# A change to a kernel

A Trainium2 kernel in raw Bass. Each change is traced through the code before it is run; then its result is given, and at the end why.

## The inputs

From the reference program:

~~~python
D_MODEL = 2048
BATCH = 1
SEQ = 512
DEPTH = 1
D_MIX = D_MODEL
D_ATTN = D_MIX // 2
D_CONV = D_MIX - D_ATTN
ATTN_HEAD_DIM = 64
ATTN_VALUE_DIM = 2 * ATTN_HEAD_DIM
N_ATTN_HEADS = D_ATTN // ATTN_VALUE_DIM
QK_COLS = N_ATTN_HEADS * 2 * ATTN_HEAD_DIM
V_COLS = N_ATTN_HEADS * ATTN_VALUE_DIM
GLU_COLS = 2 * D_CONV
D_IN_PROJ = 2 * QK_COLS + V_COLS + GLU_COLS
CONV_WIDTH = 31
QUERY_BLOCK = 128
REL_BUCKETS = 32
REL_MAX_EXACT = REL_BUCKETS // 2
REL_MAX_DISTANCE = 128
PEER_HEADS = 8
PEER_N_KEYS = 128
PEER_N_EXPERTS = PEER_N_KEYS * PEER_N_KEYS
PEER_KEY_DIM = 256
PEER_HALF_DIM = PEER_KEY_DIM // 2
PEER_TOPK = 16
PEER_TOKEN_BLOCK = 128
LN_EPS = 1e-5
DEEPNORM_ALPHA = (2.0 * DEPTH) ** 0.25
DEEPNORM_BETA = (8.0 * DEPTH) ** -0.25
kernel_name = "hybrid_diffattn_conformer_peer_deepnorm"
_drawn_inputs = setup_inputs
def setup_inputs(seed: int = 0) -> dict:
    key = jax.random.key(seed)
    ks = jax.random.split(key, 24)
    f32 = jnp.float32
    nrm = lambda k, shape: jax.random.normal(k, shape, f32)
    L = DEPTH
    return {
        "x": nrm(ks[0], (BATCH, SEQ, D_MODEL)),
        "w_in": nrm(ks[1], (L, D_MODEL, D_IN_PROJ)) * D_MODEL ** -0.5,
        "b_glu": 0.02 * nrm(ks[2], (L, GLU_COLS)),
        "conv_w": nrm(ks[3], (L, CONV_WIDTH, D_CONV)) * CONV_WIDTH ** -0.5,
        "conv_b": 0.02 * nrm(ks[4], (L, D_CONV)),
        "conv_ln_g": 1.0 + 0.02 * nrm(ks[5], (L, D_CONV)),
        "conv_ln_b": 0.02 * nrm(ks[6], (L, D_CONV)),
        "lambda_q1": 0.1 * nrm(ks[7], (L, ATTN_HEAD_DIM)),
        "lambda_k1": 0.1 * nrm(ks[8], (L, ATTN_HEAD_DIM)),
        "lambda_q2": 0.1 * nrm(ks[9], (L, ATTN_HEAD_DIM)),
        "lambda_k2": 0.1 * nrm(ks[10], (L, ATTN_HEAD_DIM)),
        "subln_g": 1.0 + 0.02 * nrm(ks[11], (L, ATTN_VALUE_DIM)),
        "rel_bias": 0.1 * nrm(ks[12], (REL_BUCKETS, N_ATTN_HEADS)),
        "w_out": nrm(ks[13], (L, D_MIX, D_MODEL)) * (D_MIX ** -0.5) * DEEPNORM_BETA,
        "ln1_g": 1.0 + 0.02 * nrm(ks[14], (L, D_MODEL)),
        "ln1_b": 0.02 * nrm(ks[15], (L, D_MODEL)),
        "peer_wq": nrm(ks[16], (L, D_MODEL, PEER_HEADS * PEER_KEY_DIM)) * D_MODEL ** -0.5,
        "peer_keys": nrm(ks[17], (L, PEER_HEADS, 2, PEER_N_KEYS, PEER_HALF_DIM)) * PEER_HALF_DIM ** -0.5,
        "peer_u": nrm(ks[18], (L, PEER_N_EXPERTS, D_MODEL)) * D_MODEL ** -0.5,
        "peer_v": nrm(ks[19], (L, PEER_N_EXPERTS, D_MODEL)) * DEEPNORM_BETA,
        "ln2_g": 1.0 + 0.02 * nrm(ks[20], (L, D_MODEL)),
        "ln2_b": 0.02 * nrm(ks[21], (L, D_MODEL)),
    }
def setup_inputs(seed=0):
    import zlib
    import numpy as np
    out = dict(_drawn_inputs(seed))
    spreads = {}
    factors = {'b_glu': 2.91,
     'conv_ln_g': 2.832,
     'conv_ln_b': 3.117,
     'lambda_q2': 3.453,
     'lambda_k2': 5.172,
     'ln2_g': 8.247,
     'ln2_b': 7.945,
     'lambda_q1': 3.561,
     'lambda_k1': 4.627,
     'subln_g': 2.932}
    for name, (base, spread) in spreads.items():
        noise = np.random.default_rng([zlib.crc32(name.encode()), seed]).standard_normal(out[name].shape)
        drawn = base * np.exp(spread * noise) if base else spread * noise
        out[name] = __import__('jax').numpy.asarray(drawn.astype(out[name].dtype))
    for name, factor in factors.items():
        out[name] = (out[name] * factor).astype(out[name].dtype)
    return out
~~~

## The kernel

This version passes the check below. Parts that the changes do not touch are left out, as marked.

~~~python
import math
from contextlib import ExitStack, contextmanager
import numpy as np
import concourse.bass as bass
from concourse import mybir
from concourse.alu_op_type import AluOpType as ALU
F32 = mybir.dt.float32
F32R = mybir.dt.float32r
BF16 = mybir.dt.bfloat16
U32 = mybir.dt.uint32
ACT = mybir.ActivationFunctionType
AX_X = mybir.AxisListType.X
P = 128
T = 512
TT = T // P
D = 2048
KT = D // P
CB = 512
HEADS = 8
DH = 64
DC = 1024
CT = DC // P
TAPS = 31
BUCKETS = 32
MAX_EXACT = BUCKETS // 2
MAX_DISTANCE = 128
PH = 8
NK = 128
TOPK = 16
HC = 2 * PH
EPS = 1e-5
ALPHA = 2.0 ** 0.25
LAMBDA_INIT = 0.8 - 0.6 * math.exp(-0.3 * 0)
MASKED = -1.0e30
TAKEN = -3.0e38
QK_COLS = HEADS * 2 * DH
V_COL0 = 2 * QK_COLS
GLU_COL0 = V_COL0 + HEADS * 2 * DH
PIECES = 4
LOADS = KT // PIECES
B_QK, B_V, B_OUT, B_WQ, BLOCKS = 4, 8, 10, 14, 18
GROUPS = NK // PIECES
ROUTE_CHUNKS = 6
GATE_CHUNKS = 4
QUADS = P // 4 // GATE_CHUNKS
STORE_CHUNKS = 4
AHEAD = TT * (ROUTE_CHUNKS + GATE_CHUNKS) + STORE_CHUNKS
AHEAD_GROUPS = AHEAD // PIECES
BV = 640
SPAN = T + P - 1
def bucket_ranges():
    out = [[] for _ in range(BUCKETS)]
    for n in range(T):
        b = n
        if n >= MAX_EXACT:
            b = MAX_EXACT + int(math.log(n / MAX_EXACT) / math.log(MAX_DISTANCE / MAX_EXACT) * (BUCKETS - MAX_EXACT))
            b = min(b, BUCKETS - 1)
        out[b].append(n)
    return [(o[0], o[-1]) if o else None for o in out]
class Steps:
    def __init__(self, eng, sem, start=0):
        self.eng, self.sem, self.total = eng, sem, start
    def __call__(self, ins):
        self.total = self.total + 1
        return ins.then_inc(self.sem, 1)
    def wait(self, behind=0):
        self.eng.wait_ge(self.sem, self.total - behind)
    @contextmanager
    def loop(self, start, end, per):
        before = self.total
        with self.eng.Fori(start, end) as i:
            self.total = before + (i - start) * per
            yield i
        self.total = before + (end - start) * per
def layer(nc, x, w_in, b_glu, conv_w, conv_b, conv_ln_g, conv_ln_b, lq1, lk1, lq2, lk2, subln_g,
          rel_bias, w_out, ln1_g, ln1_b, peer_wq, peer_keys, peer_u, peer_v, ln2_g, ln2_b, out):
    bias_rows = nc.dram_tensor("bias_rows", [HEADS, BV], F32, kind="Internal")
    gates = nc.dram_tensor("gates", [NK, NK, T], F32, kind="Internal")
    acts = nc.dram_tensor("acts", [NK, NK, T], F32, kind="Internal")
    scores_d = nc.dram_tensor("scores", [TT, P, HC * NK], F32, kind="Internal")
    resid = nc.dram_tensor("resid", [TT, P, D], F32, kind="Internal")
    top = [16512]
    def place(name, shape, dt, at=None):
        size = int(np.prod(shape[1:])) * {F32: 4, F32R: 4, BF16: 2, U32: 4}[dt]
        if at is None:
            at = top[0]
            top[0] += (size + 31) // 32 * 32
        return nc.alloc_sbuf_tensor_at(name, shape, dt, offset=at), at, at + size
    def fixed(name, shape, dt):
        return place(name, shape, dt)[0]
    actT = fixed("actT", [P, 2, KT, T], F32R)
    raw, RAW, _ = place("raw", [P, 2, PIECES, CB], F32)
    hl, HL, _ = place("hl", [P, PIECES, 2, CB], F32R)
    acc, ACC, _ = place("acc", [P, TT, D], F32)
    ident = fixed("ident", [P, P], F32)
    ones = fixed("ones", [P, P], F32)
# ... lines 97 to 112 left out
    X = top[0]
    END = 229344
    def region(name, shape, dt, at):
        h, _, end = place(name, shape, dt, at)
        assert end <= END, (name, end - END)
        return h, (end + 31) // 32 * 32
    xrow, _ = region("xrow", [P, TT, D], F32, ACC)
# ... lines 120 to 155 left out
    gbuf, e_ = region("gbuf", [P, NK, P], F32, X)
# ... lines 157 to 160 left out
    raw_v, e_ = region("raw_v", [P, 2, PIECES, CB], F32, X)
    gb2, _ = region("gb2", [P, 2, D], F32, X)
    hl_v, e_ = region("hl_v", [P, PIECES, 2, CB], F32R, e_)
# ... lines 164 to 168 left out
    with ctx:
        psum = ctx.enter_context(nc.psum_tensor("psum", [P, 8, CB], F32))
        def sem(name):
            return ctx.enter_context(nc.semaphore(name))
# ... lines 173 to 245 left out
        g_mm = sem("g_mm")
        g_ev = sem("g_ev")
        g_out = [sem(f"g_out{r}") for r in range(4)]
# ... lines 249 to 253 left out
        res_in = sem("res_in")
# ... lines 255 to 259 left out
        ut_lo = sem("ut_lo")
# ... lines 261 to 269 left out
        RT_STEPS = 136
        PARAMS = 11 * 16
        PRODUCTS = ((0, 0), (0, 1), (1, 0))
        def wait_bank(eng, b, c):
            if c < 3:
                eng.wait_ge(bank_done, b * 3 + (c + 1))
            else:
                eng.wait_ge(piece_used, b * KT + (KT + PIECES))
        block = ctx.enter_context(nc.Block())
        @block.sync
        def _(sp):
            for tt in range(TT):
                sp.dma_start(xrow[:, tt, :], x[0, tt * P:(tt + 1) * P, :]).then_inc(x_in[tt], 16)
            def load(n, slot, w, row, col, dst=raw):
                if not (isinstance(n, int) and n < 2):
                    sp.wait_ge(piece_lo, n * PIECES - PIECES)
                src = w[0, bass.ds(row, PIECES * P), bass.ds(col, CB)]
                sp.dma_start(dst[:, slot, :, :], src.rearrange("(j p) c -> p j c", p=P)).then_inc(raw_in[slot], 16)
            def load_block(b, w, col, r0=0):
                for r in range(r0, LOADS):
                    load(b * LOADS + r, r % 2, w, r * PIECES * P, col)
# ... lines 291 to 297 left out
            sp.dma_start(sub_g[:, :], subln_g.rearrange("a p -> p a")).then_inc(par_in, 16)
            for n, v in enumerate((lq1, lk1, lq2, lk2)):
                sp.dma_start(lam_in[:, n, :], bass.AP(v.tensor, v.offset, [[0, P], [1, DH]])).then_inc(par_in, 16)
            sp.dma_start(rel_t[:, :], rel_bias.rearrange("b h -> h b"), allow_slow_non_contiguous=True).then_inc(par_in, 16)
            load(1, 1, w_in, PIECES * P, glu_col[0])
            sp.wait_ge(bv_built, 1)
            sp.dma_start(bias_rows.ap(), bv[:, :]).then_inc(bias_out, 16)
            load_block(0, w_in, glu_col[0], 2)
            for b in range(1, B_QK):
                load_block(b, w_in, glu_col[b])
            sp.wait_ge(bias_out, 16)
            def load_bias(h, slot):
                sp.dma_start(bias_t[:, slot, :],
                             bass.AP(bias_rows, h * BV, [[1, P], [1, T]])).then_inc(bias_in[slot], 16)
# ... lines 312 to 320 left out
            for tt in range(TT):
                sp.dma_start(acc[:, tt, :], x[0, tt * P:(tt + 1) * P, :]).then_inc(x_again, 16)
            with sp.Fori(0, HEADS // 2 - 1) as i:
                for hh in range(2):
                    sp.wait_ge(at_add, i * 8 + (4 * hh + 4))
                    load_bias(i * 2 + (hh + 2), hh)
            sp.wait_ge(at_pv, HEADS * TT + 2)
            for n, v in enumerate((ln1_g, ln1_b)):
                sp.dma_start(gb1[:, n, :], bass.AP(v.tensor, v.offset, [[0, P], [1, D]])).then_inc(gb_in, 16)
            load_block(B_OUT, w_out, 0, 2)
# ... lines 331 to 336 left out
            for tt in range(TT):
                sp.wait_ge(acc_ok, tt + 1)
                sp.dma_start(resid.ap()[tt], acc[:, tt, :]).then_inc(res_st, 16)
            for tt in range(TT):
                sp.wait_ge(sc_ok, 4 * tt + 4)
                sp.dma_start(scores_d.ap()[tt], sc_all[:, tt, :]).then_inc(sc_st, 16)
            sp.wait_ge(sc_st, TT * 16)
            def load_scores(tt):
                sp.dma_start(sc[:, :, :].rearrange("p h n -> p (h n)"), scores_d.ap()[tt]).then_inc(sc_in, 16)
            def load_u(n, slot):
                if not (isinstance(n, int) and n < 2):
                    sp.wait_ge(ut_ps, n * 4 - 4)
                sp.dma_start(u_in[:, slot, :], peer_u[0, bass.ds(n * P, P), :]).then_inc(u_ld[slot], 16)
            def store_acts(n, slot):
                sp.wait_ge(gelu_ok, n + 3)
                sp.dma_start(acts.ap()[bass.ds(n, 1), :, :].rearrange("a j t -> j (a t)"), act_o[:, slot, :]
                             ).then_inc(act_st[slot], 16)
            def load_weights(m, c):
                sp.wait_ge(w_made, m + 1)
                sp.dma_start(gate_in[:, c, :], gates.ap()[bass.ds(m, 1), :, :].rearrange("a j t -> j (a t)")
                             ).then_inc(g_ld[c], 16)
                sp.wait_ge(w_lo, m + 1)
                sp.wait_ge(act_st[c % 2], (m - (c % 2)) * 8 + 32)
                sp.dma_start(act_in[:, c, :], acts.ap()[bass.ds(m, 1), :, :].rearrange("a j t -> j (a t)")
                             ).then_inc(act_ld[c], 16)
            def load_v(g, c):
                load((g + BLOCKS) * LOADS + c, c % 2, peer_v, g * (PIECES * P), c * CB, raw_v)
            for s in range(2):
                sp.sem_inc(act_st[s], 16)
            sp.wait_ge(piece_lo, BLOCKS * KT)
            load_u(0, 0)
            load_u(1, 1)
            load_scores(0)
            n0 = 0
            for tt in range(TT):
                with sp.Fori(0, ROUTE_CHUNKS // 2) as i:
                    for c in range(2):
                        load_u(i * 2 + (n0 + c + 2), c)
                        store_acts(i * 2 + (n0 + c), c)
                n0 += ROUTE_CHUNKS
                if tt + 1 < TT:
                    sp.wait_ge(rt, RT_STEPS * (tt + 1))
                    load_scores(tt + 1)
                with sp.Fori(0, GATE_CHUNKS // 2) as i:
                    for c in range(2):
                        load_u(i * 2 + (n0 + c + 2), c)
                        store_acts(i * 2 + (n0 + c), c)
                n0 += GATE_CHUNKS
                sp.wait_ge(g_ev, 32 * (tt + 1) + 2)
                for r in range(4):
                    i4 = slice(r * NK // 4, (r + 1) * NK // 4)
                    sp.dma_start(gates.ap().rearrange("i j t -> j i t")[:, i4, tt * P:(tt + 1) * P],
                                 gbuf[:, i4, :]).then_inc(g_out[r], 16)
            sp.wait_ge(g_mm, T + 8)
            for tt in range(TT):
                sp.dma_start(acc[:, tt, :], resid.ap()[tt]).then_inc(res_in, 16)
            with sp.Fori(0, STORE_CHUNKS // 2) as i:
                for c in range(2):
                    load_u(i * 2 + (n0 + c + 2), c)
                    store_acts(i * 2 + (n0 + c), c)
            n0 += STORE_CHUNKS
            assert n0 == AHEAD
            for r in range(4):
                sp.wait_ge(g_out[r], TT * 16)
            for c in range(4):
                load_weights(c, c)
            load_v(0, 0)
            load_v(0, 1)
            def group_loads(g, with_u, last_u, last):
                for c in range(4):
                    if c < 2:
                        load_v(g, c + 2)
                    elif not last:
                        load_v(g + 1, c - 2)
                    if not last:
                        load_weights(g * 4 + (4 + c), c)
                    n = g * 4 + (AHEAD + c)
                    if with_u:
                        if not (last_u and c >= 2):
                            load_u(n + 2, c % 2)
                        store_acts(n, c % 2)
            with sp.Fori(0, GROUPS - AHEAD_GROUPS - 1) as g:
                group_loads(g, True, False, False)
            group_loads(GROUPS - AHEAD_GROUPS - 1, True, True, False)
            with sp.Fori(GROUPS - AHEAD_GROUPS, GROUPS - 1) as g:
                group_loads(g, False, False, False)
            group_loads(GROUPS - 1, False, False, True)
            sp.wait_ge(piece_lo, (BLOCKS + GROUPS) * KT)
            for n, v in enumerate((ln2_g, ln2_b)):
                sp.dma_start(gb2[:, n, :], bass.AP(v.tensor, v.offset, [[0, P], [1, D]])).then_inc(ln2_in, 16)
            for tt in range(TT):
                sp.wait_ge(ln_y, TT + tt + 1)
                sp.dma_start(out[0, tt * P:(tt + 1) * P, :], acc[:, tt, :]).then_inc(y_out, 16)
            sp.wait_ge(y_out, TT * 16)
            for s in range(2):
                sp.wait_ge(act_st[s], NK // 2 * 16 + 16)
        @block.gpsimd
        def _(pool):
# ... lines 435 to 448 left out
            pool.wait_ge(consts, 8)
            def lows(p, k0, k1, raw=raw, hl=hl):
                for k in range(k0, k1):
                    slot = k % PIECES
                    pool.wait_ge(piece_hi, p + (k + 1))
                    nc.gpsimd.tensor_tensor(hl[:, slot, 1, :], raw[:, k // PIECES % 2, slot, :],
                                            hl[:, slot, 0, :].bitcast(F32), ALU.subtract).then_inc(piece_lo, 1)
            lows(0, 0, PIECES)
            with pool.Fori(0, B_OUT) as b:
                lows(b * KT, PIECES, KT + PIECES)
            for ct in range(CT):
                pool.wait_ge(cl_hi, ct + 1)
# ... lines 461 to 463 left out
            with pool.Fori(0, HEADS) as h:
                pool.wait_ge(at_log, h * TT + 4)
                for m in range(2):
                    nc.gpsimd.tensor_tensor(qz[:, m, :], qk[:, bass.ds(h, 1), :].rearrange("p a t -> p (a t)"),
                                            bass.AP(map_scale, m, [[2, P], [0, T]]), ALU.mult).then_inc(qz_ok, 1)
            with pool.Fori(B_OUT, BLOCKS - 1) as b:
                lows(b * KT, PIECES, KT + PIECES)
            lows((BLOCKS - 1) * KT, PIECES, KT)
            def u_low(n, kq):
                pool.wait_ge(ut_raw, n * 4 + (kq + 3))
                nc.gpsimd.tensor_tensor(utT[:, kq, 1, :, :], ut_raw_s[:, kq % 2, :, :],
                                        utT[:, kq, 0, :, :].bitcast(F32), ALU.subtract).then_inc(ut_lo, 1)
            with pool.Fori(0, AHEAD) as n:
                for kq in range(4):
                    u_low(n, kq)
            def weight_lows(n, c):
                pool.wait_ge(w_hi, n + 1)
                nc.gpsimd.tensor_tensor(w_hl[:, c, 1, :], act_in[:, c, :], w_hl[:, c, 0, :].bitcast(F32),
                                        ALU.subtract).then_inc(w_lo, 1)
            pool.sem_inc(w_lo, 4)
            lows(BLOCKS * KT, 0, PIECES, raw_v, hl_v)
            for c in range(4):
                weight_lows(c, c)
            with pool.Fori(0, GROUPS - 1) as g:
                lows((g + BLOCKS) * KT, PIECES, KT + PIECES, raw_v, hl_v)
                for c in range(4):
                    weight_lows(g * 4 + (4 + c), c)
            lows((BLOCKS + GROUPS - 1) * KT, PIECES, KT, raw_v, hl_v)
        @block.scalar
        def _(act):
            def highs(p, load0, k0, k1, raw=raw, hl=hl):
                for k in range(k0, k1):
                    slot, rs = k % PIECES, k // PIECES % 2
                    if slot == 0:
                        act.wait_ge(raw_in[rs], load0 * 32 + 16 * (k // PIECES // 2 + 1))
                    act.wait_ge(piece_used, p + (k + 1))
                    nc.scalar.activation(hl[:, slot, 0, :], raw[:, rs, slot, :], ACT.Copy).then_inc(piece_hi, 1)
            def block_highs(b, k0=PIECES, k1=KT + PIECES, raw=raw, hl=hl):
                highs(b * KT, b, k0, k1, raw, hl)
            act.sem_inc(sig_ok, 4)
            act.sem_inc(at_o, 1)
            act.sem_inc(qk_ok, 8)
            act.sem_inc(qp_ok, 8)
            act.sem_inc(g_ev, 2)
            act.sem_inc(gelu_ok, 2)
            block_highs(0, 0, PIECES)
            act.wait_ge(chan_t, 1)
            nc.scalar.activation(chan[:, :, :], psum[:, 7, 0:CT * (TAPS + 5)].rearrange("p (c r) -> p c r", c=CT),
                                 ACT.Copy).then_inc(chan_ok, 1)
            def transposed_highs(base):
                for u in range(TT * 4):
                    tt, kq = u // 4, u % 4
                    act.wait_ge(tr_ps, base + u + 1)
                    nc.scalar.activation(actT[:, 0, 4 * kq:4 * kq + 4, tt * P:(tt + 1) * P],
                                         psum[:, u % 4, :].rearrange("p (k t) -> p k t", k=4),
                                         ACT.Copy).then_inc(tr_hi, 1)
# ... lines 520 to 523 left out
            with act.Fori(0, 2) as j:
                block_highs(j * 2)
                act.wait_ge(glu_ok, j * 4 + 4)
                for c in range(4):
                    wait_bank(act, j * 2, c)
                    nc.scalar.activation(sig[:, c, :], psum[:, c, :], ACT.Sigmoid,
                                         bias=chan[:, bass.ds(j * 4 + c, 1), TAPS + 4:TAPS + 5].rearrange("p a b -> p (a b)")
                                         ).then_inc(sig_ok, 1)
                block_highs(j * 2 + 1)
            with act.Fori(0, 2) as i:
                for half in range(2):
                    block_highs(i * 2 + (B_QK + half))
                    for c in range(4):
                        wait_bank(act, i * 2 + (B_QK + half), c)
# ... lines 538 to 544 left out
            for half in range(2):
                block_highs(B_V + half)
                if half == 0:
                    for c in range(4):
# ... lines 549 to 564 left out
            def exps(s, t):
                act.wait_ge(at_max, s + 1)
                for m in range(2):
                    e = ex[:, t % 2, m, 0:(t + 1) * P]
                    nc.scalar.activation(e, e, ACT.Exp, bias=neg_max[:, t % 2, m:m + 1],
                                         accum_out=esum[:, t % 2, m:m + 1]).then_inc(at_exp, 1)
            def keep_head(h):
                act.wait_ge(at_pv, h * TT + (TT + 2))
                act.wait_ge(at_o, h + 1)
                o = qk[:, bass.ds(h, 1), :].rearrange("p a t -> p (a t)")
                nc.scalar.activation(o, psum[:, 6, :], ACT.Copy)
                for t in range(TT):
                    last = nc.scalar.activation(junk[:, t, :], psum[:, 6, t * P:(t + 1) * P], ACT.Square,
                                                accum_out=ms[:, bass.ds(h * TT + t, 1)])
                last.then_inc(at_o, 1)
            def attention_heads(h, last):
                for k in range(2 * TT):
                    s, t = h * TT + k, k % TT
                    if not (last and k == 2 * TT - 1):
                        exps(s + 1, (t + 1) % TT)
                    act.wait_ge(at_tr, s + 2)
                    act.wait_ge(at_pv, s + 1)
                    nc.scalar.activation(pT[:, t % 2, 0:(t + 1) * P], psum[:, 4 + t % 2, 0:(t + 1) * P],
                                         ACT.Copy).then_inc(at_pt, 1)
                    if k == TT:
                        keep_head(h)
                keep_head(h + 1)
# ... lines 592 to 606 left out
            for tt in range(TT):
                nc.scalar.activation(acc[:, tt, :], acc[:, tt, :], ACT.Copy, scale=ALPHA).then_inc(acc_ok, 1)
            for r in range(4):
                act.wait_ge(keys_t, r + 1)
                nc.scalar.activation(keysT[:, 4 * r:4 * r + 4, :], psum[:, 4 + r, :].rearrange("p (k n) -> p k n", k=4),
                                     ACT.Copy).then_inc(keys_ok, 1)
            for b in range(B_WQ, BLOCKS):
                half = b % 2
                block_highs(b, PIECES, KT + PIECES if b + 1 < BLOCKS else KT)
                for c in range(4):
                    wait_bank(act, b, c)
                    nc.scalar.activation(qp[:, 4 * (b - B_WQ) + c, :], psum[:, 4 * half + c, :], ACT.Copy).then_inc(qp_ok, 1)
            act.wait_ge(res_st, TT * 16)
            for tt in range(TT):
                for r in range(4):
                    act.wait_ge(sc_ps, 4 * tt + r + 1)
                    nc.scalar.activation(sc_all[:, tt, 4 * r * NK:4 * (r + 1) * NK],
                                         psum[:, 4 * (tt % 2) + r, :], ACT.Copy).then_inc(sc_ok, 1)
            def u_high(n, kq, keep_raw):
                squares = psum[:, 4 + kq % 2, :].rearrange("p (k e) -> p k e", k=4)
                act.wait_ge(ut_ps, n * 4 + (kq + 1))
                act.wait_ge(ut_used, n * 4 + (kq + 1))
                nc.scalar.activation(utT[:, kq, 0, :, :], squares, ACT.Copy).then_inc(ut_hi, 1)
                if keep_raw:
                    act.wait_ge(ut_lo, n * 4 + (kq + 1))
                    nc.scalar.activation(ut_raw_s[:, kq % 2, :, :], squares, ACT.Copy).then_inc(ut_raw, 1)
            def gelu(n, c):
                act.wait_ge(ut_used, n * 4 + 8)
                act.wait_ge(act_st[c % 2], (n - (c % 2)) * 8 + 16)
                nc.scalar.activation(act_o[:, c % 2, :], psum[:, 6 + c % 2, :], ACT.Gelu).then_inc(gelu_ok, 1)
            def weight_highs(m, c):
                act.wait_ge(w_made, m + 5)
                if not (isinstance(m, int) and m < 4):
                    act.wait_ge(piece_used, m * 4 - 3 * c + (BLOCKS * KT - 16 + 12 + 1 + PIECES))
                nc.scalar.activation(w_hl[:, c, 0, :], act_in[:, c, :], ACT.Copy).then_inc(w_hi, 1)
            def keep_gates(quad, tt, b):
                act.wait_ge(g_mm, quad * 4 + (tt * P + 12))
                nc.scalar.activation(gbuf[:, :, bass.ds(quad * 4, 4)].rearrange("p i t -> p t i"),
                                     psum[:, b, :].rearrange("p (t i) -> p t i", t=4), ACT.Copy).then_inc(g_ev, 1)
            u_high(0, 0, True)
            u_high(0, 1, True)
            def plain_chunks(n0, count, last):
                def pair(i, end):
                    for c in range(2):
                        n = i * 2 + (n0 + c)
                        u_high(n, 2, True)
                        u_high(n, 3, True)
                        for kq in range(2):
                            u_high(n + 1, kq, not (end and c))
                        gelu(n, c)
                if last:
                    with act.Fori(0, count // 2 - 1) as i:
                        pair(i, False)
                    pair(count // 2 - 1, True)
                else:
                    with act.Fori(0, count // 2) as i:
                        pair(i, False)
            n0 = 0
            for tt in range(TT):
                plain_chunks(n0, ROUTE_CHUNKS - 2, False)
                act.wait_ge(rt, RT_STEPS * tt + 123)
                nc.scalar.activation(ij[:, 2, :], ij[:, 2, :], ACT.Exp).then_inc(g_exp, 1)
                plain_chunks(n0 + ROUTE_CHUNKS - 2, 2, False)
                n0 += ROUTE_CHUNKS
                if tt:
                    for r in range(4):
                        act.wait_ge(g_out[r], 16 * tt)
                with act.Fori(0, GATE_CHUNKS // 2) as i:
                    for c in range(2):
                        n = i * 2 + (n0 + c)
                        for part in range(4):
                            for b in range(2):
                                keep_gates(i * (2 * QUADS) + (c * QUADS + 2 * part + b), tt, b)
                            if part < 2:
                                u_high(n, 2 + part, True)
                            if part == 2:
                                gelu(n, c)
                        u_high(n + 1, 0, True)
                        u_high(n + 1, 1, True)
                n0 += GATE_CHUNKS
            plain_chunks(n0, STORE_CHUNKS, True)
            for r in range(4):
                act.wait_ge(g_out[r], TT * 16)
            block_highs(BLOCKS, 0, PIECES, raw_v, hl_v)
            for c in range(4):
                weight_highs(c, c)
            def expert_group(g, with_u, last_u):
                for c in range(4):
                    n = g * 4 + (AHEAD + c)
                    k0 = PIECES * c
                    if c:
                        block_highs(g + BLOCKS, k0, k0 + 1, raw_v, hl_v)
                    if with_u:
                        u_high(n, 2, False)
                    if c:
                        block_highs(g + BLOCKS, k0 + 1, k0 + 2, raw_v, hl_v)
                    if with_u:
                        u_high(n, 3, False)
                    if c:
                        block_highs(g + BLOCKS, k0 + 2, k0 + 4, raw_v, hl_v)
                    if with_u:
                        if not (last_u and c == 3):
                            u_high(n + 1, 0, False)
                            u_high(n + 1, 1, False)
                        gelu(n, c)
                block_highs(g + BLOCKS, KT, KT + PIECES, raw_v, hl_v)
                for c in range(4):
                    weight_highs(g * 4 + (4 + c), c)
            with act.Fori(0, GROUPS - AHEAD_GROUPS - 1) as g:
                expert_group(g, True, False)
            expert_group(GROUPS - AHEAD_GROUPS - 1, True, True)
            with act.Fori(GROUPS - AHEAD_GROUPS, GROUPS - 1) as g:
                expert_group(g, False, False)
            block_highs(BLOCKS + GROUPS - 1, PIECES, KT, raw_v, hl_v)
            act.wait_ge(ln_stat, 40)
            nc.scalar.activation(ln_rstd[:, :, :], ln_mv[:, :, 1:2], ACT.Sqrt, bias=EPS).then_inc(ln_std, 1)
        @block.tensor
        def _(pe):
            pe.sem_inc(piece_used, PIECES)
            pe.sem_inc(at_tr, 1)
            pe.sem_inc(at_pv, 2)
            pe.sem_inc(at_log, 4)
            pe.sem_inc(g_mm, 8)
            pe.sem_inc(ut_used, 4)
            pe.wait_ge(consts, 8)
            pe.wait_ge(par_in, PARAMS)
            for ct in range(CT):
                last = nc.tensor.transpose(psum[:, 7, ct * (TAPS + 5):(ct + 1) * (TAPS + 5)],
                                           rows[:, ct * P:(ct + 1) * P], ident[0:TAPS + 5, 0:TAPS + 5])
            last.then_inc(chan_t, 1)
            def transposes(base, src, ready):
                for u in range(TT * 4):
                    tt, kq = u // 4, u % 4
                    if kq == 0:
                        ready(tt)
                    if base + u >= 4:
                        pe.wait_ge(tr_lo, base + u - 3)
                    for kk in range(4):
                        last = nc.tensor.transpose(psum[:, u % 4, kk * P:(kk + 1) * P],
                                                   src[:, tt, (4 * kq + kk) * P:(4 * kq + kk + 1) * P], ident[:, :])
                    last.then_inc(tr_ps, 1)
            transposes(0, xrow, lambda tt: pe.wait_ge(x_in[tt], 16))
            def column_block(b, first_bank, weights_stationary):
                for k in range(KT):
                    slot = k % PIECES
                    pe.wait_ge(piece_lo, b * KT + (k + 1))
                    for c in range(4):
                        for n, (wi, ai) in enumerate(PRODUCTS):
                            w = hl[:, slot, wi, :]
                            a = actT[:, ai, k, :]
                            if weights_stationary:
                                lhsT, rhs = w[:, c * P:(c + 1) * P], a
                            else:
                                lhsT, rhs = a[:, c * P:(c + 1) * P], w
                            last = nc.tensor.matmul(psum[:, first_bank + c, :], lhsT, rhs,
                                                    start=(k == 0 and n == 0), stop=(k == KT - 1 and n == 2))
                        if k == KT - 1 and c < 3:
                            last.then_inc(bank_done, 1)
                    last.then_inc(piece_used, 1)
# ... lines 766 to 792 left out
            def logits(h, s, t):
                if t == 0:
                    pe.wait_ge(qz_ok, h * 2 + 2)
                pe.wait_ge(at_add, s)
                for m in range(2):
                    last = nc.tensor.matmul(psum[:, 2 * (t % 2) + m, 0:(t + 1) * P], qz[:, m, t * P:(t + 1) * P],
                                            qk[:, bass.ds(h + HEADS, 1), 0:(t + 1) * P].rearrange("p a t -> p (a t)"),
                                            start=True, stop=True)
                last.then_inc(at_log, 1)
            def values(h, s, t):
                pe.wait_ge(at_pt, s + 1)
                if t == 0:
                    pe.wait_ge(at_o, h + 1)
                for j in range(t + 1):
                    last = nc.tensor.matmul(psum[:, 6, t * P:(t + 1) * P], pT[:, t % 2, j * P:(j + 1) * P],
                                            vN[:, j, bass.ds(h * P, P)], start=j == 0, stop=j == t)
                last.then_inc(at_pv, 1)
# ... lines 810 to 836 left out
            with pe.Fori(0, 2) as i:
# ... lines 838 to 840 left out
                column_block(i * 2 + (B_OUT + 1), 4, False)
            transposes(16, acc, lambda tt: pe.wait_ge(ln_y, tt + 1))
            pe.wait_ge(keys_ld, 16)
            for r in range(4):
# ... lines 845 to 864 left out
            def pick_transposes(tt):
                pe.wait_ge(rt, RT_STEPS * tt + 135)
                for n in range(3):
                    last = nc.tensor.transpose(psum[:, 2, n * P:(n + 1) * P], ij[:, n, :], ident[:, :])
                last.then_inc(pick_t, 1)
            def gate_tables(quad, tt, b):
                pe.wait_ge(hot_ok, quad + (tt * 32 + 1))
                pe.wait_ge(g_ev, quad + (tt * 32 + 1))
                for t in range(4):
                    nc.tensor.matmul(psum[:, b, t * P:(t + 1) * P], hot[:, b, 0, t, :], hot[:, b, 1, t, :],
                                     start=True, stop=True).then_inc(g_mm, 1)
            def u_transposes(n, c, kq, freed=ut_raw):
                if kq == 0:
                    pe.wait_ge(u_ld[c % 2], n_loads(n, c))
                pe.wait_ge(freed, n * 4 + (kq + 1))
                for kk in range(4):
                    last = nc.tensor.transpose(psum[:, 4 + kq % 2, kk * P:(kk + 1) * P],
                                               u_in[:, c % 2, (4 * kq + kk) * P:(4 * kq + kk + 1) * P], ident[:, :])
                last.then_inc(ut_ps, 1)
            def n_loads(n, c):
                return (n - (c % 2)) * 8 + 16
            def u_products(n, c, kq):
                pe.wait_ge(ut_lo, n * 4 + (kq + 3))
                if kq == 0:
                    pe.wait_ge(gelu_ok, n + 1)
                for kk in range(4):
                    for m, (ui, ai) in enumerate(PRODUCTS):
                        last = nc.tensor.matmul(psum[:, 6 + c % 2, :], utT[:, kq, ui, kk, :], actT[:, ai, 4 * kq + kk, :],
                                                start=(kq == 0 and kk == 0 and m == 0),
                                                stop=(kq == 3 and kk == 3 and m == 2))
                last.then_inc(ut_used, 1)
            def u_chunk(n, c, last=False, tables=None, freed=ut_raw, freed_next=ut_raw):
                u_products(n, c, 0)
                if tables:
                    tables(0)
                u_transposes(n, c, 2, freed)
                u_products(n, c, 1)
                if tables:
                    tables(1)
                u_transposes(n, c, 3, freed)
                u_products(n, c, 2)
                if tables:
                    tables(2)
                u_products(n, c, 3)
                if tables:
                    tables(3)
                if not last:
                    u_transposes(n + 1, (c + 1) % 4, 0, freed_next)
                    u_transposes(n + 1, (c + 1) % 4, 1, freed_next)
            def v_stage(g, c):
                for j in range(PIECES):
                    pe.wait_ge(piece_lo, (g + BLOCKS) * KT + (c * PIECES + j + 1))
                    if c == 0:
                        pe.wait_ge(w_lo, g * 4 + (j + 5))
                    for tt in range(TT):
                        if j == 0:
                            pe.wait_ge(v_added, (g * 4 + c) * 4 + (tt + 1))
                        for m, (wi, vi) in enumerate(PRODUCTS):
                            last = nc.tensor.matmul(psum[:, tt, :], w_hl[:, j, wi, tt * P:(tt + 1) * P], hl_v[:, j, vi, :],
                                                    start=(j == 0 and m == 0), stop=(j == PIECES - 1 and m == 2))
                        if j == PIECES - 1 and tt < TT - 1:
                            last.then_inc(v_ready, 1)
                    last.then_inc(piece_used, 1)
            u_transposes(0, 0, 0)
            u_transposes(0, 0, 1)
            n0 = 0
            for tt in range(TT):
                with pe.Fori(0, ROUTE_CHUNKS // 2) as i:
                    for c in range(2):
                        u_chunk(i * 2 + (n0 + c), c)
                n0 += ROUTE_CHUNKS
                pick_transposes(tt)
                with pe.Fori(0, GATE_CHUNKS // 2) as i:
                    for c in range(2):
                        def tables(part):
                            for b in range(2):
                                gate_tables(i * (2 * QUADS) + (c * QUADS + 2 * part + b), tt, b)
                        u_chunk(i * 2 + (n0 + c), c, tables=tables)
                n0 += GATE_CHUNKS
            with pe.Fori(0, STORE_CHUNKS // 2) as i:
                for c in range(2):
                    u_chunk(i * 2 + (n0 + c), c)
            with pe.Fori(0, GROUPS - AHEAD_GROUPS - 1) as g:
                for c in range(4):
                    u_chunk(g * 4 + (AHEAD + c), c, freed=ut_lo, freed_next=ut_lo)
                    v_stage(g, c)
            g = GROUPS - AHEAD_GROUPS - 1
            for c in range(4):
                u_chunk(g * 4 + AHEAD + c, c, last=c == 3, freed=ut_lo, freed_next=ut_lo)
                v_stage(g, c)
            with pe.Fori(GROUPS - AHEAD_GROUPS, GROUPS) as g:
# ... lines 956 to 958 left out
        def _(dve):
            dve.sem_inc(glu_ok, 4)
            dve.sem_inc(conv_step, 1)
            dve.sem_inc(out_ok, 8)
            dve.sem_inc(ut_lo, 2)
            dve.sem_inc(ut_raw, 2)
            dve.sem_inc(w_made, 4)
# ... lines 966 to 968 left out
            nc.vector.tensor_copy(bv[:, P - 1:P - 1 + MAX_EXACT], rel_t[:, 0:MAX_EXACT])
            for b, span in enumerate(bucket_ranges()):
                if b >= MAX_EXACT and span:
                    n = span[1] - span[0] + 1
# ... lines 973 to 977 left out
            nc.vector.reduce_sum(lam_s[:, :], lam_pr[:, :, :], AX_X).then_inc(lam_step, 1)
            nc.vector.tensor_scalar(sub_g[:, :], sub_g[:, :], 1.0 - LAMBDA_INIT, None, ALU.mult)
            def transposed_lows(base):
                for u in range(TT * 4):
                    tt, kq = u // 4, u % 4
                    at = (slice(None), slice(4 * kq, 4 * kq + 4), slice(tt * P, (tt + 1) * P))
                    dve.wait_ge(tr_hi, base + u + 1)
                    nc.vector.tensor_tensor(actT[:, 1, at[1], at[2]], psum[:, u % 4, :].rearrange("p (k t) -> p k t", k=4),
                                            actT[:, 0, at[1], at[2]].bitcast(F32), ALU.subtract).then_inc(tr_lo, 1)
# ... lines 987 to 990 left out
            dve.wait_ge(lam_step, 3)
            nc.vector.tensor_scalar(neg_lam[:, :], neg_lam[:, :], -LAMBDA_INIT, None, ALU.add).then_inc(lam_step, 1)
            dve.wait_ge(lam_step, 4)
            dve.wait_ge(chan_ok, 1)
# ... lines 995 to 1026 left out
            def add_bias(i, s, t, slot):
                n = (t + 1) * P
                if t == 0:
                    dve.wait_ge(bias_in[slot], i * 16 + 16)
                dve.wait_ge(at_log, s + 5)
                if not (isinstance(s, int) and s == 0):
                    dve.wait_ge(at_tr, s)
                row = bass.AP(bias_t, slot * T + n - 1, [[2 * T, P], [0, 2], [-1, n]])
                nc.vector.tensor_tensor(ex[:, t % 2, :, 0:n], psum[:, 2 * (t % 2):2 * (t % 2) + 2, 0:n], row,
                                        ALU.add).then_inc(at_add, 1)
            def maxima(s, t):
                dve.wait_ge(at_add, s + 1)
                nc.vector.tensor_reduce(neg_max[:, t % 2, :], ex[:, t % 2, :, 0:(t + 1) * P], AX_X, ALU.max,
                                        negate=True).then_inc(at_max, 1)
# ... lines 1041 to 1068 left out
            def head_scale(h):
                o = qk[:, h, :].rearrange("p (t d) -> p t d", t=TT)
                r = bass.AP(ms, h * TT, [[HEADS * TT, P], [1, TT], [0, P]])
                nc.vector.tensor_tensor(o, o, r, ALU.mult).then_inc(fin_n, 1)
# ... lines 1073 to 1080 left out
            with dve.Fori(0, 2) as i:
                for half in range(2):
# ... lines 1083 to 1088 left out
                    for tt in range(TT):
                        dve.wait_ge(out_ok, i * 8 + (4 * half + tt + 1 + 8))
                        nc.vector.bn_stats(ln_stats[:, tt, bass.ds(i * 2 + half, 1), :].rearrange("p a s -> p (a s)"),
                                           acc[:, tt, cols]).then_inc(ln_stat, 1)
            def layer_norm(which, gb, gb_sem):
                dve.wait_ge(ln_stat, 20 * which + 16)
# ... lines 1095 to 1126 left out
            def route_tile(tt):
                dve.wait_ge(sc_in, tt * 16 + 16)
                top16(sc, sc2, top_v, top_i, HC)
                route.wait()
                first = bass.AP(top_v, 0, [[HC * TOPK, P], [2 * TOPK, PH], [1, TOPK], [0, TOPK]])
                second = bass.AP(top_v, TOPK, [[HC * TOPK, P], [2 * TOPK, PH], [0, TOPK], [1, TOPK]])
                route(nc.vector.tensor_tensor(cand[:, :, :].rearrange("p h (a b) -> p h a b", a=TOPK), first, second, ALU.add))
                route.wait()
                top16(cand, spare3, best_v, best_c, PH)
# ... lines 1136 to 1138 left out
                route(nc.vector.tensor_tensor(ij[:, 2, :].rearrange("p (h k) -> p h k", h=PH), best_v[:, :, :], head_max,
                                              ALU.subtract))
                route(nc.vector.tensor_scalar(pick_u[:, 0, :, :], best_c[:, :, :], 4, None, ALU.logical_shift_right))
                route(nc.vector.tensor_scalar(pick_u[:, 1, :, :], best_c[:, :, :], 15, None, ALU.bitwise_and))
                route.wait()
                route(nc.vector.tensor_copy(pick_f[:, :, :, :], pick_u[:, :, :, :]))
# ... lines 1145 to 1163 left out
            def hot_rows(quad, tt, b):
                dve.wait_ge(g_mm, quad * 4 + (tt * P + 4))
                i_row = bass.AP(iota_row, 0, [[P, P], [0, 4], [1, P]])
                j_of = bass.AP(picks, quad * 4 + P, [[3 * P, P], [1, 4], [0, P]])
                nc.vector.tensor_tensor(hot[:, b, 0, :, :], i_row, j_of, ALU.is_equal)
                for t in range(4):
                    at = bass.ds(quad * 4 + t, 1)
                    last = nc.vector.tensor_scalar(hot[:, b, 1, t, :], iota_row[:, :], picks[:, 0, at], picks[:, 2, at],
                                                   ALU.is_equal, ALU.mult)
                last.then_inc(hot_ok, 1)
            for tt in range(TT):
                route_tile(tt)
                assert route.total == RT_STEPS * (tt + 1)
                route.wait()
                with dve.Fori(0, P // 8) as i:
                    for b in range(2):
                        hot_rows(i * 2 + b, tt, b)
            def u_low(n, kq):
                dve.wait_ge(ut_hi, n * 4 + (kq + 1))
                nc.vector.tensor_tensor(utT[:, kq, 1, :, :], psum[:, 4 + kq % 2, :].rearrange("p (k e) -> p k e", k=4),
                                        utT[:, kq, 0, :, :].bitcast(F32), ALU.subtract).then_inc(ut_lo, 1)
            def gate(m, c):
                dve.wait_ge(act_ld[c], m * 4 + (16 - 4 * c))
                dve.wait_ge(g_ld[c], m * 4 + (16 - 4 * c))
                nc.vector.tensor_tensor(act_in[:, c, :], act_in[:, c, :], gate_in[:, c, :], ALU.mult).then_inc(w_made, 1)
            def accumulate(g, c):
                for tt in range(TT):
                    v = g * 4 + c
                    if tt < TT - 1:
                        dve.wait_ge(v_ready, v * 3 + (tt + 1))
                    else:
                        dve.wait_ge(piece_used, v * PIECES + (BLOCKS * KT + 2 * PIECES))
                    a = acc[:, tt, c * CB:(c + 1) * CB]
                    nc.vector.tensor_tensor(a, a, psum[:, tt, :], ALU.add).then_inc(v_added, 1)
            u_low(AHEAD, 0)
            u_low(AHEAD, 1)
            for c in range(4):
                gate(c, c)
            dve.wait_ge(res_in, TT * 16)
            def expert_group(g, with_u, last_u):
                for c in range(4):
                    n = g * 4 + (AHEAD + c)
                    if with_u:
                        u_low(n, 2)
                        u_low(n, 3)
                        if not (last_u and c == 3):
                            u_low(n + 1, 0)
                            u_low(n + 1, 1)
                    gate(g * 4 + (4 + c), c)
                    accumulate(g, c)
            with dve.Fori(0, GROUPS - AHEAD_GROUPS - 1) as g:
                expert_group(g, True, False)
            expert_group(GROUPS - AHEAD_GROUPS - 1, True, True)
            with dve.Fori(GROUPS - AHEAD_GROUPS, GROUPS - 1) as g:
                expert_group(g, False, False)
            for c in range(4):
                accumulate(GROUPS - 1, c)
                for tt in range(TT):
                    dve.wait_ge(v_added, (GROUPS * 4 - 4 + c) * 4 + tt + 1 + 4)
                    nc.vector.bn_stats(ln_stats[:, tt, c, :], acc[:, tt, c * CB:(c + 1) * CB]).then_inc(ln_stat, 1)
            layer_norm(1, gb2, ln2_in)
_INS = ["x", "w_in", "b_glu", "conv_w", "conv_b", "conv_ln_g", "conv_ln_b", "lambda_q1", "lambda_k1", "lambda_q2",
        "lambda_k2", "subln_g", "rel_bias", "w_out", "ln1_g", "ln1_b", "peer_wq", "peer_keys", "peer_u", "peer_v",
        "ln2_g", "ln2_b"]
def kernel(**inputs):
# ... lines 1229 to 1232 left out
    for name in _INS:
        a = np.ascontiguousarray(inputs[name])
        arrays[f"in_{name}"] = a
        args.append(nc.dram_tensor(f"in_{name}", a.shape, mybir.dt.from_np(a.dtype), kind="ExternalInput").ap())
    out = nc.dram_tensor("out", (1, T, D), F32, kind="ExternalOutput").ap()
# ... lines 1238 to 1241 left out
~~~

## The check

Each version is built for the chip and then run in the instruction-level simulator with its race detector on. The run must end, and the outputs must be finite and agree with the reference within bounds. A version can fail by a data race, a semaphore race, a deadlock, NaN or inf, wrong values, a read of memory that it has not written, or a refusal by the build. The simulator fills memory that was never written with NaN and refuses most reads of bytes that still belong to an earlier tile. The race detector takes semaphore waits and drains, with what follows from them, as order. Queue order serves between TensorE's matmuls and transposes, except in the row-tile case below; on another engine it does not order a compute instruction's write after an earlier compute instruction's read, whatever the distance. It also counts as data races, when nothing orders them, two engines on one PSUM bank and 32-partition quadrant, reads included; two matmuls from different row tiles of one tiling mode into one bank and quadrant; and two Pool instructions in which different Q7 cores both read or both write the same 16 partitions, the cores being counted from each operand's start partition. A wait on an engine's compute instruction covers its earlier compute instructions. Most reads of SBUF or PSUM bytes last written under another tensor's name are refused, padding included.

## Change 1, to the kernel above

~~~diff
--- before.py
+++ after.py
@@ -383,25 +383,26 @@
                         store_acts(i * 2 + (n0 + c), c)
                 n0 += GATE_CHUNKS
                 sp.wait_ge(g_ev, 32 * (tt + 1) + 2)
-                for r in range(4):
+                for r in (0, 3, 1, 2):
                     i4 = slice(r * NK // 4, (r + 1) * NK // 4)
                     sp.dma_start(gates.ap().rearrange("i j t -> j i t")[:, i4, tt * P:(tt + 1) * P],
                                  gbuf[:, i4, :]).then_inc(g_out[r], 16)
-            sp.wait_ge(g_mm, T + 8)
-            for tt in range(TT):
-                sp.dma_start(acc[:, tt, :], resid.ap()[tt]).then_inc(res_in, 16)
             with sp.Fori(0, STORE_CHUNKS // 2) as i:
                 for c in range(2):
                     load_u(i * 2 + (n0 + c + 2), c)
                     store_acts(i * 2 + (n0 + c), c)
             n0 += STORE_CHUNKS
             assert n0 == AHEAD
-            for r in range(4):
-                sp.wait_ge(g_out[r], TT * 16)
+            sp.wait_ge(g_out[0], TT * 16)
+            load_v(0, 0)
+            load_v(0, 1)
+            sp.wait_ge(g_out[3], TT * 16)
             for c in range(4):
                 load_weights(c, c)
-            load_v(0, 0)
-            load_v(0, 1)
+            for tt in range(TT):
+                sp.dma_start(acc[:, tt, :], resid.ap()[tt]).then_inc(res_in, 16)
+            for r in range(1, 3):
+                sp.wait_ge(g_out[r], TT * 16)
             def group_loads(g, with_u, last_u, last):
                 for c in range(4):
                     if c < 2:
@@ -485,8 +486,9 @@
             for c in range(4):
                 weight_lows(c, c)
             with pool.Fori(0, GROUPS - 1) as g:
-                lows((g + BLOCKS) * KT, PIECES, KT + PIECES, raw_v, hl_v)
+                lows((g + BLOCKS) * KT, PIECES, KT, raw_v, hl_v)
                 for c in range(4):
+                    lows((g + BLOCKS) * KT, KT + c, KT + c + 1, raw_v, hl_v)
                     weight_lows(g * 4 + (4 + c), c)
             lows((BLOCKS + GROUPS - 1) * KT, PIECES, KT, raw_v, hl_v)
         @block.scalar
@@ -677,17 +679,13 @@
                         for part in range(4):
                             for b in range(2):
                                 keep_gates(i * (2 * QUADS) + (c * QUADS + 2 * part + b), tt, b)
-                            if part < 2:
-                                u_high(n, 2 + part, True)
-                            if part == 2:
-                                gelu(n, c)
-                        u_high(n + 1, 0, True)
-                        u_high(n + 1, 1, True)
+                            u_high(n + part // 2, (2 + part) % 4, True)
+                        gelu(n, c)
                 n0 += GATE_CHUNKS
             plain_chunks(n0, STORE_CHUNKS, True)
-            for r in range(4):
-                act.wait_ge(g_out[r], TT * 16)
+            act.wait_ge(g_out[1], TT * 16)
             block_highs(BLOCKS, 0, PIECES, raw_v, hl_v)
+            act.wait_ge(g_out[2], TT * 16)
             for c in range(4):
                 weight_highs(c, c)
             def expert_group(g, with_u, last_u):
@@ -709,8 +707,8 @@
                             u_high(n + 1, 0, False)
                             u_high(n + 1, 1, False)
                         gelu(n, c)
-                block_highs(g + BLOCKS, KT, KT + PIECES, raw_v, hl_v)
                 for c in range(4):
+                    block_highs(g + BLOCKS, KT + c, KT + c + 1, raw_v, hl_v)
                     weight_highs(g * 4 + (4 + c), c)
             with act.Fori(0, GROUPS - AHEAD_GROUPS - 1) as g:
                 expert_group(g, True, False)
@@ -905,11 +903,12 @@
                 u_products(n, c, 2)
                 if tables:
                     tables(2)
+                if not last:
+                    u_transposes(n + 1, (c + 1) % 4, 0, freed_next)
                 u_products(n, c, 3)
                 if tables:
                     tables(3)
                 if not last:
-                    u_transposes(n + 1, (c + 1) % 4, 0, freed_next)
                     u_transposes(n + 1, (c + 1) % 4, 1, freed_next)
             def v_stage(g, c):
                 for j in range(PIECES):
~~~

### Trace

1. The diff in order.
 - Sync: the `gbuf` stores are issued as quarters 0, 3, 1, 2. `sp.wait_ge(g_mm, T + 8)` goes. The `resid`→`acc` loads move after `load_weights`. The `g_out` waits are split among `load_v`, `load_weights` and the end.
 - Pool: `lows` for k=16..19 alternates with `weight_lows`, touching `hl_v`, `w_hl`, `piece_lo` and `w_lo`.
 - Scalar: the gate-chunk order is changed (`u_high`, `gelu`, banks 4-7). The `g_out` waits are split around `block_highs`. k=16..19 highs alternate with `weight_highs`.
 - Tensor: `u_transposes(n + 1, ..., 0)` now comes before `u_products(n, c, 3)` in every non-last `u_chunk` (bank 4, `ut_raw`/`ut_lo`, `ut_ps`).

2. Do the split `g_out` waits still cover `gbuf`? Each quarter is 32·128·4 = 16384 bytes from X. `raw_v` is 2·4·512·4 = 16384 bytes at X, so it is quarter 0, and `load_v` follows `g_out[0]` ≥ 64. `hl_v` is the next 16384 bytes, quarter 1, and its first writes follow `act.wait_ge(g_out[1], TT * 16)`. Pool writes there only after `piece_hi`. The addresses of `w_hl`, `gate_in` and `act_in` are in left-out lines; their waits (`g_out[2]`, `g_out[3]`) fit quarters 2 and 3, and nothing printed contradicts that. Each `g_out[r]` still gets one +16 per tile, and later stores of a tile follow an ACT wait on the earlier ones through `g_ev`.

3. What did the removed `g_mm` wait order? It held the `acc` reload until all gate matmuls were done (520). The sync queue already waited `g_ev` ≥ 32·4+2 = 130 before the last gate stores. The last `keep_gates` (quad 31, tt 3) waits `g_mm` ≥ 124+384+12 = 520, so the order survives through that line. The reload is only later than before. DVE still has `dve.wait_ge(res_in, TT * 16)` after its four gates, and those need only `load_weights`, issued earlier. `load_weights(3, 3)` waits `act_st[1]` ≥ 48, the store of chunk 3, long done. No cycle appears.

4. Can `load_v(0, 0)` be issued early? It waits `piece_lo` ≥ 72·4−4 = 284, and 288 was reached before `load_u(0, 0)`. That is satisfied.

5. Interleaved k=16..19 in the expert groups. For c=0, `highs` has slot 0, rs 0, and waits `raw_in[0]` at `load0 * 32 + 48` as before; c=1..3 read the same load, already waited for. The `piece_used` value is p+17+c, and `weight_highs(4g+4+c)` waits 16g+16+c+289, which is also p+17+c with p=16g+288. Both become true after v_stage(g, 3), j=c. Could ACT and Pool cross? Both run 16, weight 0, 17, weight 1, and so on. Sync's `load_v(g+1, 1)` needs `piece_lo` ≥ p+16, which Pool gives before the alternation; then `load_weights(4g+7, 3)` can be issued, so `w_made` for all four arrives. `load_v(g+1, 2)` needs p+20, which comes from the four interleaved lows with no need of that load. No deadlock here.

6. Gate chunks. ACT now does keep, u(n,2); keep, u(n,3); keep, u(n+1,0); keep, u(n+1,1); gelu(n). PE does products 0, tables 0, transpose 2, products 1, tables 1, transpose 3, products 2, tables 2, transpose (n+1,0), products 3, tables 3, transpose (n+1,1). Take n=6, the first gate chunk. ACT at u(7,0) needs `ut_ps` ≥ 29, issued before products 3, so it does not wait on anything behind its own third and fourth keeps. Tables 3 uses quads 6 and 7, needing evictions of quads 4 and 5, done in the third keep. `gelu(6)` waits `ut_used` ≥ 32, products (6,3). Products (7,0) waits `gelu_ok` ≥ 8, six real gelus, which is gelu(5), the last before. Bank 6+c%2 is therefore safe, and no cycle forms.

7. Is bank 4 free at the moved transpose? For plain chunks `freed_next=ut_raw`, threshold 4(n+1)+1 = 4n+5. With 2 pre-added this is 4n+3 raw copies, ending at (n,2), the last user of bank 4. In expert groups the threshold on `ut_lo` means low (n,2) has finished its PSUM read. Data are safe.

8. What else did the old position order? `ut_lo` has two incrementing engines: Pool's `u_low` for chunks 0..43 (AHEAD = 4·10+4 = 44) and DVE's `u_low(AHEAD, 0)` onward. Something must order the hand-over. Formerly PE ran `u_products(43, 1, 3)`, which waits `ut_lo` ≥ 43·4+6 = 178 = 2 + 176 Pool lows, and only then `u_transposes(44, ..., 0)`. ACT's `u_high(44, 0, ...)` needs `ut_ps` ≥ 177, DVE needs `ut_hi` ≥ 177, so the first DVE increment came after all 176 Pool increments.

9. The new order at chunk 43: products 2 waits `ut_lo` ≥ 177, so 175 Pool lows are in, through (43,2). Then transpose (44,0) waits `ut_raw` ≥ 177, i.e. raw (43,2). It does not need Pool's low (43,3). ACT does `u_high(43, 3, True)`: its raw copy waits `ut_lo` ≥ 176, only low (43,1). After this, `u_high(44, 0, False)`, because `not (end and c)` is false for the last pair; with `keep_raw` false it skips the `ut_lo` wait. Its other wait is `ut_used` ≥ 177, products (43,0). Then DVE's `u_low(AHEAD, 0)` waits only `ut_hi` ≥ 177 and increments `ut_lo`.

10. Does anything else order DVE's increment after Pool's low (43,3)? Pool starts that low when raw (43,3) increments `ut_raw`; ACT meanwhile does the high of (44,0) and DVE its subtract. DVE before it has only routing and `hot_rows`, with no later wait tied to `ut_lo`. The two increments are unordered. PE's products (43,3) waits `ut_lo` ≥ 178, from a level of 177: either DVE's low (44,0) or Pool's low (43,3) can meet it. If DVE's comes first, the matmul reads `utT[:, 3, 1]` while Pool writes it. Timing need not favour Pool, as the Trainium skill's GPSIMD Engine Reference puts its two-input elementwise work at about half VectorE's speed. That is a wait that different increments can meet, with a data race behind it.

11. Is the same weakness present in the other chunks? For n<43 all lows are Pool's and for n≥44 all DVE's, each one in-order stream. Only the hand-over is exposed.

12. Weighing: the moved transpose removes the only chain ordering DVE's first `ut_lo` increment behind Pool's last. The ambiguity exists in the dependency structure on every schedule. The possible stale or racing `utT` read is its consequence and depends on timing. The re-split `g_out` waits, the interleaving and the gate-chunk order hold as printed. The forecast is a semaphore race on `ut_lo` at the end of the store chunks.

Verdict before the run: it fails with a semaphore race (chance of passing: 6 in 100).

### Result

The version failed with a semaphore race.

~~~text
SemaphoreRace: DVE (I-14438) increments semaphore 203:ut_lo from 178 to 179 and is not ordered after PE (I-10811)'s wait for it >= 178, which can be met by Pool (I-1669) (incremented it to 178) and also by this update: on hardware the wait may pass after either.
~~~

## Trying a fix

Steps 8 to 10 found this: DVE's increment from 178 to 179 is `u_low(AHEAD, 0)`, PE's wait for 178 is products (43,3), and Pool's update is its last low. DVE must follow that low; waiting there keeps the moved transpose.

~~~diff
--- before.py
+++ after.py
@@ -1195,4 +1195,5 @@
                     a = acc[:, tt, c * CB:(c + 1) * CB]
                     nc.vector.tensor_tensor(a, a, psum[:, tt, :], ALU.add).then_inc(v_added, 1)
+            dve.wait_ge(ut_lo, AHEAD * 4 + 2)
             u_low(AHEAD, 0)
             u_low(AHEAD, 1)
~~~

The threshold is 44·4+2 = 178: two initial increments and all 176 Pool lows. Every later DVE increment then follows those counted by PE's wait. The new risk is a cycle, but Pool's low (43,3) needs only raw (43,3) from ACT, which needs nothing of DVE's expert phase. The left-out lines for `w_hl`, `gate_in` and `act_in` leave a smaller risk in the split `g_out` waits. A pass is likely. Chance of passing: 89 in 100.

The patched version passed the check.

The pass confirms that the hand-over of `ut_lo` is now ordered; the patched version was not run on a chip. The patch cures the fault and leaves the moved transpose in place at every chunk. It gives up one overlap: DVE's first subtract of chunk 44 can no longer run beside Pool's last low. The split `g_out` waits and the interleaving passed with the rest, but no run tested them alone.

## Why change 1 failed

For a wait for at least a count, an uncounted increment is safe when ordered after the wait or after the increments that it counted; the check's message applies this. In the kernel above PE's own program order supplied the first kind of order, and the repair supplies the second. By the code a chip could be harmed too: if DVE won, the matmuls could read `utT[:, 3, 1]` before Pool had finished it.

The trace in hindsight. The forecast was right, and by the true cause. Steps 8 to 10 decided it, and their counts hold when recounted: 2 + 176 = 178, raw (43,2) at `ut_raw` 177, and low (43,1) at 176. Step 2 left the places of `w_hl`, `gate_in` and `act_in` open, since they are in left-out lines, and said so.

The failing run settled the doubt about the `ut_lo` hand-over. The patched version passed with the split `g_out` waits, the interleaved lows and highs and the new gate-chunk order untouched, which agrees with steps 2 to 6 but tests no hunk alone. How often DVE would win on a chip stays open.

To carry over. When work is moved ahead of a wait and a semaphore passes from one incrementing engine to another, check at the hand-over whether an increment of the second engine that the wait does not count is still ordered behind the increments that it counts or behind the wait itself, not only whether the moved instruction's buffer is free.
